# A change to a kernel

A Trainium2 kernel in raw Bass. Each change is traced through the code before it is run; then its result is given, and at the end why.

## The inputs

From the reference program:

~~~python
D_MODEL = 1024
BATCH = 1
SEQ = 256
DEPTH = 1
MEM_LEN = 256
POOL_WINDOWS = (2, 4, 8, 16)
N_POOL_GROUPS = 4
D_POOL = D_MODEL
POOL_GROUP = D_POOL // N_POOL_GROUPS
D_LRU = D_MODEL
N_LRU_HEADS = 4
LRU_BLOCK = D_LRU // N_LRU_HEADS
CONV_WIDTH = 4
RG_C = 8.0
N_XATTN_HEADS = 4
XATTN_HEAD_DIM = D_MODEL // N_XATTN_HEADS
N_EXPERTS = 32
TOP_K = 4
D_EXPERT = D_MODEL
SWIGLU_LIMIT = 7.0
SWIGLU_ALPHA = 1.702
EXPERT_BLOCK = 256
RMS_EPS = 1e-6
OFF_POOL = 0
OFF_LRU_X = OFF_POOL + D_POOL
OFF_LRU_Y = OFF_LRU_X + D_LRU
OFF_GATE_A = OFF_LRU_Y + D_LRU
OFF_GATE_B = OFF_GATE_A + D_MODEL
D_IN_TOTAL = OFF_GATE_B + D_MODEL
kernel_name = "hybrid_pool_rglru_xattn_moe"
~~~

The reference program's inputs, by name, type and shape:

~~~text
x: float32 [1, 256, 1024]
mem: float32 [1, 256, 1024]
norm_mix: float32 [1, 1024]
w_in: float32 [1, 1024, 5120]
w_pool_group: float32 [1, 4, 256, 256]
pool_scale: float32 [1, 1024]
w_pool_proj: float32 [1, 1024, 1024]
conv_w: float32 [1, 4, 1024]
conv_b: float32 [1, 1024]
lru_w_a: float32 [1, 4, 256, 256]
lru_b_a: float32 [1, 1024]
lru_w_x: float32 [1, 4, 256, 256]
lru_b_x: float32 [1, 1024]
lru_lambda: float32 [1, 1024]
w_lru_proj: float32 [1, 1024, 1024]
w_mix_out: float32 [1, 1024, 1024]
norm_xattn: float32 [1, 1024]
norm_mem: float32 [1, 1024]
w_q: float32 [1, 1024, 1024]
w_kv: float32 [1, 1024, 2048]
w_o: float32 [1, 1024, 1024]
norm_moe: float32 [1, 1024]
w_router: float32 [1, 1024, 32]
b_router: float32 [1, 32]
w_gate_up: float32 [1, 32, 1024, 2048]
b_gate_up: float32 [1, 32, 2048]
w_down: float32 [1, 32, 1024, 1024]
b_down: float32 [1, 32, 1024]
norm_final: float32 [1024]
~~~

## The kernel

This version passes the check below. Parts that the changes do not touch are left out, as marked.

~~~python
from contextlib import ExitStack
import concourse.bass as bass
from concourse import mybir
F32 = mybir.dt.float32
F32R = mybir.dt.float32r
BF16 = mybir.dt.bfloat16
I32 = mybir.dt.int32
U32 = mybir.dt.uint32
ALU = mybir.AluOpType
ACT = mybir.ActivationFunctionType
AX = mybir.AxisListType
P = 128
D = 1024
KT = D // P
T = 256
TT = T // P
HEADS = 4
HD = D // HEADS
WINDOWS = (2, 4, 8, 16)
PAD = max(WINDOWS)
CONV = 4
EPS = 1e-6
EXPERTS = 32
TOPK = 4
LIMIT = 7.0
ALPHA = 1.702
CHUNK = 2048
BANK = 512
SLOTS = 64
ROUNDS = T // SLOTS
GU_CHUNKS = KT
DN_CHUNKS = KT // 2
PER_EXPERT = GU_CHUNKS + DN_CHUNKS
RAW = 6
# ... lines 35 to 40 stand in the diff
NCOL = KT * (len(COLS) - 1 + CONV)
CONST = {}
_at = 0
for _name, _n in (("ident", P), ("fold", SLOTS), ("before", P), ("ones", P), ("iota", T), ("inv", len(WINDOWS) * PAD)):
# ... lines 45 to 47 left out
DENSE = {}
_at = 0
for _name, _n in (("k", 4), ("v", 4), ("lrux", 4), ("pool", 4), ("ra", 1), ("rx", 1), ("grp", 1), ("gelu", 4),
                  ("ga", 4), ("gb", 4), ("pp", 4), ("lp", 4), ("mix", 4), ("q", 4), ("o", 4)):
# ... lines 52 to 69 stand in the diff
    used, partial = [], 0
    names = list(DENSE)
    for i, name in enumerate(names):
        count = (DENSE[names[i + 1]] if i + 1 < len(names) else NDENSE) - DENSE[name]
        for j in range(count):
            if name in TOKEN_MAJOR and j < count - 1:
                partial += 1
                used.append(("chunk_used", partial))
            elif name in TOKEN_MAJOR or count == 1:
                used.append(("unit_done", UNIT[name] + 4))
# ... lines 80 to 85 stand in the diff
    sem = lambda name: ctx.enter_context(nc.semaphore(name))
# ... lines 87 to 103 stand in the diff
        rows = lambda s: s[:, 0:plain].rearrange("p (t d) -> p t d", d=D)
        padded = lambda s: s[:, 0:wide].rearrange("p (k t) -> p k t", t=PAD + T)
# ... lines 106 to 119 stand in the diff
        n16 = TT * D
        xpart = [v.rearrange("p (t d) -> p t d", d=D)
                 for v in (half[0][:, 0:n16], half[0][:, n16:2 * n16], half[1][:, 0:n16])]
        onehot = half[1][:, n16:n16 + TT * SLOTS].rearrange("p (t c) -> p t c", c=SLOTS)
        rest_rows = rows(s8)
        gated = s5[:, 0:2 * D]
        x32, h32 = (s6[:, i * D:(i + 1) * D].rearrange("p (k c) -> p k c", c=2 * SLOTS) for i in range(2))
        gate, up, sig, lin = (s8[:, BANK * i:BANK * (i + 1)].rearrange("p (k c) -> p k c", c=SLOTS) for i in range(4))
        dlow, drow = s7[0:SLOTS, 0:D], s7[0:SLOTS, D:2 * D]
# ... lines 129 to 135 stand in the diff
        def carve(n):
            at[0] += n
            assert at[0] <= 1000
# ... lines 139 to 142 left out
        logit, pick, rankp, gmat, rowid, roundid, tmp = (carve(TT * EXPERTS).rearrange("p (t e) -> p t e", e=EXPERTS)
# ... lines 144 to 149 left out
        idx8 = sb("idx8", [P, 8 * TT], U32)
        sloti = sb("sloti", [P, TOPK * TT], I32)
        pick16 = sb("pick16", [P, TT, EXPERTS], BF16)
        mat16 = sb("mat16", [P, 2, P], BF16)
# ... lines 154 to 170 stand in the diff
            return r * PER_ROUND + e * PER_EXPERT + (CHUNKS_0 - DN_CHUNKS + i)
        def place(i):
            return NDENSE - DN_CHUNKS + i
        def fills(r, e, i):
            return r * (PER_ROUND // RAW) + e * (PER_EXPERT // RAW) + (place(i) // RAW + 1)
        def needed_rounds(eng):
            eng.wait_ge(S["route_done"], 1)
            return eng.value_load(nround_i[0:1, 0:1], min_val=1, max_val=ROUNDS)
# ... lines 179 to 191 stand in the diff
                    .then_inc(loaded[place(i) % RAW], 16)
            def down_chunk(r, e, i, k):
                sp.wait_ge(S["chunk_used"], number(r, e, i) - (RAW - 1))
                rows2 = w_down[bass.ds((e - 1) * D + k * 2 * P, 2 * P), :]
                sp.dma_start(raw[:, place(i) % RAW, :].rearrange("p (f d) -> p f d", d=D),
                             rows2.rearrange("(f p) d -> p f d", p=P)).then_inc(loaded[place(i) % RAW], 16)
            for k in range(RAW):
                name, count = used[NDENSE - RAW + k]
                sp.wait_ge(S[name], count)
                sp.dma_start(raw[:, (NDENSE + k) % RAW, :], w_gate_up[k * P:(k + 1) * P, :])\
                    .then_inc(loaded[(NDENSE + k) % RAW], 16)
# ... lines 203 to 216 left out
            for t in range(TT):
                sp.wait_ge(S["result"], t + 1)
                sp.dma_start(out[t * P:(t + 1) * P, :], res[:, t, :]).then_inc(S["written"], 16)
# ... lines 220 to 230 stand in the diff
            with pool.Fori(0, n) as r:
                with pool.Fori(0, BLOCKS) as k:
                    done = r * BLOCKS + k + 1
# ... lines 234 to 237 left out
                    pool.sem_inc(S["drow_free"], 1)
# ... lines 239 to 243 left out
                    pool.wait_ge(gathered[j], (r + 1) * 16)
        @block.scalar
# ... lines 246 to 253 stand in the diff
                                         accum_out=ssum[:, 2 * n + t:2 * n + t + 1]).then_inc(S["squared"], 1)
                act.wait_ge(S["squared"], 2 * n + 2)
                nc.scalar.activation(root[:, 2 * n:2 * n + 2], ssum[:, 2 * n:2 * n + 2], ACT.Sqrt,
                                     scale=1.0 / D, bias=EPS).then_inc(S["rooted"], 1)
            def units(name, n, fn):
                for j in range(n):
                    u = UNIT[name] + j
# ... lines 261 to 277 stand in the diff
                        ins = nc.scalar.activation(dst[:, k, :], b[:, (k % 2) * T:(k % 2 + 1) * T], ACT.Sigmoid,
                                                   bias=p_(bias, k))
                        ins.then_inc(S["freed_act"] if k % 2 else S["act_seq"], 1)
                return fn
            units("ra", 4, logistic_gate(r_f, "lru_b_a"))
            act.wait_ge(S["pool_done"], 1)
# ... lines 284 to 308 stand in the diff
                    ins = nc.scalar.activation(prob[:, j, q, :], b[:, q * T:(q + 1) * T], ACT.Exp, scale=HD ** -0.5,
                                               bias=snegm[:, 2 * j + q:2 * j + q + 1],
                                               accum_out=ssm[:, 2 * j + q:2 * j + q + 1])
                    ins.then_inc(S["freed_act"] if q else S["act_seq"], 1)
# ... lines 313 to 318 stand in the diff
            nc.scalar.activation(xpart[0], xn_rows, ACT.Copy).then_inc(S["part_hi"], 1)
            for n in (1, 2):
                act.wait_ge(S["part_rest"], n)
                nc.scalar.activation(xpart[n], rest_rows, ACT.Copy).then_inc(S["part_hi"], 1)
            act.wait_ge(S["gate_in"], 1)
            for t in range(TT):
                nc.scalar.activation(gates[:, TOPK * t:TOPK * (t + 1)], top8[:, 8 * t:8 * t + TOPK], ACT.Exp,
                                     bias=negtop[:, t:t + 1], accum_out=gsum[:, t:t + 1]).then_inc(S["gate_exp"], 1)
            act.preload_act_table(ACT.Sigmoid)
            def split(r, e, i):
                act.wait_ge(loaded[place(i) % RAW], fills(r, e, i) * 16)
                act.wait_ge(S["chunk_used"], number(r, e, i) - (SPL - 1))
                nc.scalar.activation(whi[:, place(i) % SPL, :], raw[:, place(i) % RAW, 0:SPLIT], ACT.Copy)\
                    .then_inc(S["whi_ready"], 1)
            def x_high(r, e):
                act.wait_ge(S["x_ready"], r * BLOCKS + e + 1)
                nc.scalar.activation(xpair[:, :, 0:SLOTS], x32[:, :, 0:SLOTS], ACT.Copy).then_inc(S["xhi_ready"], 1)
# ... lines 336 to 345 left out
            def gate_sigmoid(count):
                act.wait_ge(S["gate_ready"], count)
# ... lines 348 to 389 left out
        def _(dve):
# ... lines 391 to 396 left out
            def units(name, n, fn):
                for j in range(n):
                    u = UNIT[name] + j
                    dve.wait_ge(S["unit_done"], u + 1)
                    fn(j, ps[:, u % 8, :])
            two = lambda b: b.rearrange("p (k t) -> p k t", t=T)
# ... lines 403 to 408 left out
            def gained(dst, gain):
                def fn(j, b):
                    V.tensor_scalar(dst[:, 2 * j, :], b[:, 0:T], p_(gain, 2 * j), None, ALU.mult)\
                        .then_inc(S["dve_seq"], 1)
                    seq[0] += 1
                    V.tensor_scalar(dst[:, 2 * j + 1, :], b[:, T:2 * T], p_(gain, 2 * j + 1), None, ALU.mult)\
                        .then_inc(S["freed_dve"], 1)
# ... lines 416 to 422 stand in the diff
            V.memset(u_pool[:, :, 0:PAD], 0.0).then_inc(S["pads_zero"], 1)
            V.tensor_copy(mat16[:, :, :], cst[:, CONST["before"][0]:CONST["ones"][1]].rearrange(
# ... lines 425 to 430 stand in the diff
            link(V.reciprocal(lam_s, lam_s))
            link(V.tensor_tensor(lam_s, lam_s, lam_y, ALU.mult))
            link(V.tensor_tensor(lam_z, lam_s, lam_s, ALU.mult))
            link(V.tensor_scalar(lam_p, lam_z, 1.0 / 19, None, ALU.mult))
            for odd in range(17, 1, -2):
                link(V.scalar_tensor_tensor(lam_p, lam_p, 1.0 / odd, lam_z, ALU.add, ALU.mult))
# ... lines 437 to 445 stand in the diff
            dve.wait_ge(S["freed_dve"], evacuated(UNIT["lrux"] + 3)[1])
            for tap in range(CONV):
                shift = PAD - (CONV - 1) + tap
# ... lines 449 to 464 left out
            dve.wait_ge(S["freed_act"], evacuated(UNIT["pool"] + 3)[1])
# ... lines 466 to 470 left out
            for g, w in enumerate(WINDOWS):
                src = (win_a, win_b)[g % 2]
# ... lines 473 to 477 left out
            dve.sem_inc(S["pool_done"], 1)
            def scaled(j, b):
                for k in (2 * j, 2 * j + 1):
                    V.tensor_scalar(pool_f[:, k, :], b[:, (k % 2) * T:(k % 2 + 1) * T], p_("pool_scale", k), None,
                                    ALU.mult).then_inc(S["freed_dve"] if k % 2 else S["dve_seq"], 1)
# ... lines 483 to 487 left out
            V.tensor_scalar(b_f, b_f, 0.0, None, ALU.min).then_inc(S["inner_done"], 1)
            dve.wait_ge(S["freed_act"], evacuated(UNIT["rx"] + 3)[1])
            dve.wait_ge(S["mult_done"], 1)
# ... lines 491 to 496 left out
            dve.wait_ge(S["freed_act"], evacuated(UNIT["gelu"] + 3)[1])
            link(V.tensor_tensor(gtmp_f, gelu_f, gelu_f, ALU.mult))
            link(V.tensor_scalar(gtmp_f, gtmp_f, 0.044715, 1.0, ALU.mult, ALU.add))
            V.tensor_tensor(gtmp_f, gtmp_f, gelu_f, ALU.mult).then_inc(S["gelu_arg"], 1)
            dve.wait_ge(S["scan_done"], KT)
# ... lines 502 to 511 stand in the diff
                dve.wait_ge(S["freed_dve"], evacuated(UNIT["lp"] + j)[1])
# ... lines 513 to 524 stand in the diff
                V.tensor_scalar(snegm[:, 2 * j:2 * j + 2], smax[:, 2 * j:2 * j + 2], -(HD ** -0.5), None, ALU.mult)\
                    .then_inc(S["rowmax"], 1)
            units("score", 4, maxima)
            for j in range(HEADS):
                dve.wait_ge(S["freed_act"], evacuated(UNIT["score"] + j)[1])
                dve.wait_ge(S["act_seq"], 8 + j + 1)
                link(V.reciprocal(srec[:, 2 * j:2 * j + 2], ssm[:, 2 * j:2 * j + 2]))
# ... lines 532 to 538 stand in the diff
            for n in range(2):
                dve.wait_ge(S["part_hi"], n + 1)
                V.tensor_tensor(rest_rows, (xn_rows, rest_rows)[n], xpart[n], ALU.subtract)\
                    .then_inc(S["part_rest"], 1)
            dve.wait_ge(S["in_router"], 48)
            u = UNIT["logit"]
            dve.wait_ge(S["unit_done"], u + 1)
            bias = router_b.unsqueeze(1).broadcast_to([P, TT, EXPERTS])
# ... lines 547 to 553 stand in the diff
                link(V.max_index(idx8[:, 8 * t:8 * t + 8], top8[:, 8 * t:8 * t + 8], logit[:, t, :]))
                link(V.tensor_scalar(negtop[:, t:t + 1], tops(top8, t, 0), -1.0, None, ALU.mult))
            dve.sem_inc(S["gate_in"], 1)
# ... lines 557 to 563 left out
            V.tensor_copy(pick16[:], pick).then_inc(S["picked"], 1)
            dve.wait_ge(S["gate_exp"], TT)
            link(V.reciprocal(grec, gsum))
            for t in range(TT):
                mine = gates[:, TOPK * t:TOPK * (t + 1)]
# ... lines 569 to 575 left out
            dve.sem_inc(S["gmat_done"], 1)
            u = UNIT["rank"]
            dve.wait_ge(S["unit_done"], u + 1)
            got = ps[:, u % 8, 0:3 * EXPERTS].rearrange("p (t e) -> p t e", e=EXPERTS)
            link(V.tensor_copy(rankp, got[:, 0:TT, :]))
            V.tensor_reduce(cntmax, got[:, TT, :], AX.X, ALU.max).then_inc(S["freed_dve"], 1)
            dve.wait_ge(S["freed_dve"], evacuated(u)[1])
# ... lines 583 to 589 left out
            dve.sem_inc(S["route_done"], 1)
# ... lines 591 to 605 left out
            dve.wait_ge(S["unit_done"], u + 1)
            V.tensor_copy(gT[:], ps[0:EXPERTS, u % 8, 0:T]).then_inc(S["freed_dve"], 1)
            units("bd", 4, onto_residual)
            def split(r, e, i):
                dve.wait_ge(S["whi_ready"], number(r, e, i) - (CHUNKS_0 - 1))
                V.tensor_tensor(wlo[:, place(i) % SPL, :], raw[:, place(i) % RAW, 0:SPLIT],
                                whi[:, place(i) % SPL, :].bitcast(F32), ALU.subtract).then_inc(S["wlo_ready"], 1)
# ... lines 613 to 617 left out
            gain = col[:, COL["norm_moe"]:COL["norm_moe"] + KT].unsqueeze(2).broadcast_to([P, KT, SLOTS])
            def x_whole(r, e):
                dve.wait_ge(S["sel_done"], r * BLOCKS + e + 1)
                V.tensor_tensor(x32[:, :, 0:SLOTS], ps[:, 6, :].rearrange("p (k c) -> p k c", c=SLOTS), gain,
                                ALU.mult).then_inc(S["x_ready"], 1)
            def x_low(r, e):
# ... lines 624 to 629 stand in the diff
                    b = bgu_sb[:, bass.ds(e, 1), KT * n:KT * (n + 1)].rearrange("p o k -> p (o k)").unsqueeze(2)
                    V.tensor_tensor(dst, ps[:, 6 + n, :].rearrange("p (k c) -> p k c", c=SLOTS),
                                    b.broadcast_to([P, KT, SLOTS]), ALU.add).then_inc(S[name], 1)
                dve.wait_ge(S["gate_biased"], count)
                V.tensor_scalar(gate, gate, LIMIT, None, ALU.min).then_inc(S["gate_ready"], 1)
            def swiglu(count):
                dve.wait_ge(S["up_biased"], count)
                V.tensor_scalar(up, up, LIMIT, -LIMIT, ALU.min, ALU.max).then_inc(S["up_ready"], 1)
                dve.wait_ge(S["up_ready"], count)
                dve.wait_ge(S["gate_ready"], count)
                V.scalar_tensor_tensor(lin, up, 1.0, gate, ALU.add, ALU.mult).then_inc(S["lin_ready"], 1)
                dve.wait_ge(S["lin_ready"], count)
                dve.wait_ge(S["sig_ready"], count)
                V.tensor_tensor(h32[:, :, 0:SLOTS], sig, lin, ALU.mult).then_inc(S["h_ready"], 1)
            def h_low(count):
                dve.wait_ge(S["hhi_ready"], count)
                V.tensor_tensor(hpair[:, :, SLOTS:], h32[:, :, 0:SLOTS], hpair[:, :, 0:SLOTS].bitcast(F32),
                                ALU.subtract).then_inc(S["hlo_ready"], 1)
# ... lines 648 to 654 left out
            dve.sem_inc(S["drow_ready"], 1)
# ... lines 656 to 707 left out
            dve.sem_inc(S["fin_sum"], 1)
            dve.wait_ge(S["in_fin"], 16)
# ... lines 710 to 715 left out
        def _(pe):
            def begin(u):
                if u >= 8:
                    eng, count = evacuated(u - 8)
                    pe.wait_ge(freed[eng], count)
                return ps[:, u % 8, :]
            def chunk(name, j):
                n = DENSE[name] + j
                pe.wait_ge(loaded[n % RAW], 16 * (n // RAW + 1))
                return raw[:, n % RAW, :]
            def transposed(name, src):
                for j in range(KT // 2):
                    b = begin(UNIT[name] + j)
                    for k in (2 * j, 2 * j + 1):
                        for t in range(TT):
# ... lines 731 to 757 stand in the diff
                w = chunk(name, 0).rearrange("p (h k n) -> p h k n", h=HEADS, k=2)
                for h in range(HEADS):
                    b = begin(UNIT[name] + h)
                    for n in range(2):
                        for k in range(2):
# ... lines 763 to 796 stand in the diff
                for q in range(TT):
                    for k in range(2):
                        last = nc.tensor.matmul(b[:, q * T:(q + 1) * T], q_f[:, 2 * h + k, q * P:(q + 1) * P],
                                                k_f[:, 2 * h + k, :], start=k == 0, stop=k == 1)
                last.then_inc(S["unit_done"], 1)
            for h in range(HEADS):
                pe.wait_ge(S["prob_done"], TT * (h + 1))
                b = begin(UNIT["pT"] + h)
                for m in range(TT):
                    for q in range(TT):
                        at = m * T + q * P
                        last = nc.tensor.transpose(b[:, at:at + P], prob[:, h, q, m * P:(m + 1) * P], ident)
                last.then_inc(S["unit_done"], 1)
            for h in range(HEADS):
                pe.wait_ge(S["freed_act"], evacuated(UNIT["pT"] + h)[1])
                b = begin(UNIT["oT"] + h)
                for n in range(2):
                    for m in range(TT):
                        at = h * HD + n * P
# ... lines 816 to 823 stand in the diff
            pe.wait_ge(S["freed_dve"], evacuated(UNIT["xnT"] + 3)[1])
            b = begin(UNIT["logit"])
            for t in range(TT):
                for k in range(KT):
                    last = nc.tensor.matmul(b[:, t * EXPERTS:(t + 1) * EXPERTS], xn_f[:, k, t * P:(t + 1) * P],
                                            router_w[:, k, :], start=k == 0, stop=k == KT - 1)
            last.then_inc(S["unit_done"], 1)
            pe.wait_ge(S["picked"], 1)
            b = begin(UNIT["rank"])
            lower, whole = mat16[:, 0, :], mat16[:, 1, :]
            for n, terms in enumerate((((lower, 0),), ((whole, 0), (lower, 1)), ((whole, 0), (whole, 1)))):
                for i, (m, t) in enumerate(terms):
                    last = nc.tensor.matmul(b[:, n * EXPERTS:(n + 1) * EXPERTS], m, pick16[:, t, :], start=i == 0,
                                            stop=i == len(terms) - 1)
            last.then_inc(S["unit_done"], 1)
            pe.wait_ge(S["gmat_done"], 1)
            b = begin(UNIT["gT"])
            for t in range(TT):
                last = nc.tensor.transpose(b[0:EXPERTS, t * P:(t + 1) * P], gmat[:, t, :], ident)
            last.then_inc(S["unit_done"], 1)
            pe.wait_ge(S["freed_dve"], evacuated(UNIT["gT"])[1])
            for i in range(4):
                b = begin(UNIT["bd"] + i)
                t, h = i // 2, i % 2
                nc.tensor.matmul(b, gT[:, t * P:(t + 1) * P], bdown_sb[:, h * BANK:(h + 1) * BANK], start=True,
                                 stop=True).then_inc(S["unit_done"], 1)
            def chunk_products(r, e, i, pair, whole32, tiles, bank, opens, closes):
                n = number(r, e, i) - CHUNKS_0
                pe.wait_ge(loaded[place(i) % RAW], fills(r, e, i) * 16)
                pe.wait_ge(S["whi_ready"], n + 1)
                pe.wait_ge(S["wlo_ready"], n + 1)
                for b in range(4):
# ... lines 856 to 858 left out
                    if b < 3:
                        cut = slice(b * BANK, (b + 1) * BANK)
# ... lines 861 to 871 left out
            def select(r, e):
                pe.wait_ge(S["onehot_ready"], (r * BLOCKS + e + 1) * TT)
                for k in range(KT):
                    for n in range(3):
                        for t in range(TT):
                            last = nc.tensor.matmul(ps[:, 6, k * SLOTS:(k + 1) * SLOTS],
# ... lines 878 to 890 left out
            def turn(r, e):
                pe.wait_ge(S["gated_out"], (r * EXPERTS + e) * 4 + 8)
                pe.wait_ge(S["x_ready"], r * BLOCKS + e + 2)
                for j in range(2 * KT):
                    last = nc.tensor.matmul(ps[:, 6 + j // KT, (j % KT) * SLOTS:(j % KT + 1) * SLOTS],
# ... lines 896 to 970 left out
~~~

## The check

Each version is built for the chip and then run in the instruction-level simulator with its race detector on. The run must end, and the outputs must be finite and agree with the reference within bounds. A version can fail by a data race, a semaphore race, a deadlock, NaN or inf, wrong values, a read of memory that it has not written, or a refusal by the build. The simulator fills memory that was never written with NaN and refuses most reads of bytes that still belong to an earlier tile.

## Change 1, to the kernel above

~~~diff
--- before.py
+++ after.py
@@ -35,6 +35,7 @@
 SPL = 4
 BLOCKS = EXPERTS + 1
 SPLIT = 3 * BANK
+DSPL = SPL * SPLIT // CHUNK
 COLS = ["norm_mix", "norm_mem", "norm_xattn", "norm_moe", "pool_scale", "conv_b", "lru_b_a", "lru_b_x",
         "lru_lambda", "conv_w"]
 COL = {name: KT * i for i, name in enumerate(COLS)}
@@ -52,18 +53,27 @@
     DENSE[_name] = _at
     _at += _n
 NDENSE = _at
+PER_HEAD = ("ra", "rx", "grp")
+SPLIT_CHUNKS = [n for n in range(NDENSE) if n not in [DENSE[name] for name in PER_HEAD]]
+OPERANDS = ("mem", "h", "pool", "lru", "merged", "xn", "attn")
 UNIT, EVAC = {}, []
-for _name, _n, _eng in (("memT", 4, "dve"), ("k", 4, "dve"), ("v", 4, "act"), ("xT", 4, "dve"), ("lrux", 4, "dve"),
+for _name, _n, _eng in (("memT", 4, "lo"), ("k", 4, "dve"), ("v", 4, "act"), ("xT", 4, "lo"), ("lrux", 4, "dve"),
                         ("pool", 4, "act"), ("ra", 4, "act"), ("rx", 4, "act"), ("grp", 4, "dve"),
                         ("gelu", 4, "act"), ("ga", 4, "act"), ("gb", 4, "act"), ("pp", 4, "dve"), ("lp", 4, "dve"),
-                        ("mix", 4, "dve"), ("x1T", 4, "dve"), ("q", 4, "dve"), ("score", 4, "act"), ("pT", 4, "act"),
-                        ("oT", 4, "dve"), ("o", 4, "dve"), ("xnT", 4, "dve"), ("logit", 1, "dve"), ("rank", 1, "dve"),
+                        ("mix", 4, "dve"), ("x1T", 4, "lo"), ("q", 4, "dve"), ("score", 4, "act"), ("pT", 4, "act"),
+                        ("oT", 4, "lo"), ("o", 4, "dve"), ("xnT", 4, "dve"), ("logit", 1, "dve"), ("rank", 1, "dve"),
                         ("gT", 1, "dve"), ("bd", 4, "dve")):
     UNIT[_name] = len(EVAC)
     EVAC += [_eng] * _n
 NUNIT = len(EVAC)
 def evacuated(unit):
+    if EVAC[unit] == "lo":
+        for name, operand in (("memT", "mem"), ("xT", "h"), ("x1T", "xn"), ("oT", "attn")):
+            if 0 <= unit - UNIT[name] < 4:
+                return "lo", split_tiles(operand, 2 * (unit - UNIT[name]) + 1)
     return EVAC[unit], EVAC[: unit + 1].count(EVAC[unit])
+def split_tiles(operand, k):
+    return KT * OPERANDS.index(operand) + k + 1
 TOKEN_MAJOR = ("v", "mix", "o")
 CHUNKS_0 = len(TOKEN_MAJOR) * (KT // 2 - 1)
 def dense_used():
@@ -80,6 +90,7 @@
             else:
                 used.append(("unit_done", UNIT[name] + j + 1))
     return used
+USED = dense_used()
 def build(nc, x, mem, cols, consts, dense, bgu, b_router, w_router, norm_final, w_gate_up, w_down, b_down, out):
     ctx = ExitStack()
     sb = lambda name, shape, dt=F32: ctx.enter_context(nc.sbuf_tensor(name, shape, dt))
@@ -87,17 +98,22 @@
     with ctx:
         scratch = nc.dram_tensor("expert_rows", (BLOCKS * SLOTS, D), F32, kind="Internal").ap()
         raw = sb("raw", [P, RAW, CHUNK])
-        whi = sb("whi", [P, SPL, SPLIT], F32R)
-        wlo = sb("wlo", [P, SPL, SPLIT], F32R)
-        xpair = sb("xpair", [P, KT, 2 * SLOTS], F32R)
-        hpair = sb("hpair", [P, KT, 2 * SLOTS], F32R)
+        whi_all = sb("whi", [P, SPL * SPLIT], F32R)
+        wlo_all = sb("wlo", [P, SPL * SPLIT], F32R)
+        whi, wlo = (w[:, :].rearrange("p (s c) -> p s c", c=SPLIT) for w in (whi_all, wlo_all))
+        dense_hi, dense_lo = (w[:, :].rearrange("p (s c) -> p s c", c=CHUNK) for w in (whi_all, wlo_all))
+        act_hi_all = sb("act_hi", [P, KT * T], F32R)
+        act_lo_all = sb("act_lo", [P, KT * T], F32R)
+        act_hi, act_lo = (a[:, :].rearrange("p (k t) -> p k t", t=T) for a in (act_hi_all, act_lo_all))
+        pair = lambda i: act_lo_all[:, i * D:(i + 1) * D].rearrange("p (k c) -> p k c", c=2 * SLOTS)
+        xpair, hpair = pair(0), pair(1)
         res = sb("res", [P, TT, D])
         cst = sb("cst", [P, NCONST])
         col = sb("col", [P, NCOL])
         bgu_sb = sb("bgu_sb", [P, EXPERTS, 2 * KT])
         wide = KT * (PAD + T)
         plain = KT * T
-        s0, s2, s3, s4, s7, s8, s9 = (sb(f"s{i}", [P, plain]) for i in (0, 2, 3, 4, 7, 8, 9))
+        s0, s2, s3, s7, s8, s9 = (sb(f"s{i}", [P, plain]) for i in (0, 2, 3, 7, 8, 9))
         s1, s5, s6 = (sb(f"s{i}", [P, wide]) for i in (1, 5, 6))
         ps = ctx.enter_context(nc.psum_tensor("ps", [P, 8, BANK], F32))
         feat = lambda s: s[:, 0:plain].rearrange("p (k t) -> p k t", t=T)
@@ -106,14 +122,15 @@
         c_ = lambda name: cst[:, CONST[name][0]:CONST[name][1]]
         p_ = lambda name, k: col[:, COL[name] + k:COL[name] + k + 1]
         ident, fold, iota = c_("ident"), c_("fold"), c_("iota")
-        mem_rows, mem_f, k_f, v_rows = rows(s0), feat(s1), feat(s2), rows(s3)
-        xs_rows, h_f = rows(s7), feat(s4)
+        mem_rows, k_f, v_rows = rows(s0), feat(s2), rows(s3)
+        xs_rows = rows(s7)
         u_lru, xr_f = padded(s1), feat(s0)
         u_pool, win_a, win_b, pool_f = padded(s5), padded(s1), padded(s6), feat(s7)
         r_f, i_f, a_f, b_f = feat(s8), feat(s6), feat(s1), feat(s5)
         hs_f, gelu_f, gtmp_f = feat(s8), feat(s9), feat(s0)
         siga_f, sigb_f, m_f = feat(s6), feat(s1), feat(s5)
-        xn_rows, xn_f, q_f, o_f = rows(s0), feat(s4), feat(s6), feat(s8)
+        xn_rows, q_f = rows(s0), feat(s6)
+        xn_f = feat(s8)
         prob = s1[:, 0:plain].rearrange("p (h q m) -> p h q m", h=HEADS, q=TT)
         probT = s5[:, 0:plain].rearrange("p (h m q) -> p h m q", h=HEADS, m=TT)
         half = [s[:, :].bitcast(BF16) for s in (s2, s3)]
@@ -129,7 +146,7 @@
         router_w = s9[:, 0:KT * EXPERTS].rearrange("p (k e) -> p k e", e=EXPERTS)
         router_b = s9[:, KT * EXPERTS:(KT + 1) * EXPERTS]
         bdown_sb = s9[0:EXPERTS, BANK:BANK + D]
-        fin_g = s4[:, 0:D]
+        fin_g = s9[:, 0:D]
         gather = [s[:, D * i:D * (i + 1)] for s in (s0, s1, s5, s8) for i in range(2)]
         router = sb("router", [P, 1000])
         at = [0]
@@ -154,17 +171,18 @@
         nround_i = sb("nround_i", [P, 1], I32)
         gT = sb("gT", [EXPERTS, T])
         loaded = [sem(f"loaded{i}") for i in range(RAW)]
-        names = """in_x in_mem in_cst in_router in_fin
+        names = """in_x in_mem in_cst in_bgu in_router in_fin
+            dense_hi_ready dense_lo_ready hi_done lo_done
             chunk_used unit_done freed_dve freed_act squared rooted normed dve_seq act_seq
             lam_abs lam_exp pads_zero xr_done pool_done decay_done inner_done mult_done scan_done
-            gelu_arg gelu_sig yb_done m_done rowmax prob_done part_hi part_rest
-            gate_in gate_exp picked gmat_done logits_read route_done
+            gelu_arg gelu_sig yb_done m_done lam_done rowmax prob_done part_hi part_rest
+            gate_in gate_exp picked gmat_done  route_done
             onehot_ready sel_done x_ready xhi_ready xlo_ready whi_ready wlo_ready gated_out turned
             gate_biased up_biased gate_ready up_ready lin_ready sig_ready h_ready hhi_ready hlo_ready
             dlow_out drow_ready stored drow_free weighed summed fin_sum fin_sq fin_root fin_rec result written""".split()
         S = {n: sem(n) for n in names}
         gathered = [sem(f"gathered{i}") for i in range(TT * TOPK)]
-        freed = {"dve": S["freed_dve"], "act": S["freed_act"]}
+        freed = {"dve": S["freed_dve"], "act": S["freed_act"], "lo": S["lo_done"]}
         block = ctx.enter_context(nc.Block())
         PER_ROUND = PER_EXPERT * EXPERTS
         def number(r, e, i):
@@ -179,13 +197,14 @@
         @block.sync
         def _(sp):
             sp.dma_start(mem_rows, mem.rearrange("(t p) d -> p t d", p=P)).then_inc(S["in_mem"], 16)
-            sp.dma_start(res[:], x.rearrange("(t p) d -> p t d", p=P)).then_inc(S["in_x"], 16)
-            used = dense_used()
+            used = USED
             for n in range(NDENSE):
                 if n >= RAW:
                     name, count = used[n - RAW]
                     sp.wait_ge(S[name], count)
                 sp.dma_start(raw[:, n % RAW, :], dense[n]).then_inc(loaded[n % RAW], 16)
+                if n == 1:
+                    sp.dma_start(res[:], x.rearrange("(t p) d -> p t d", p=P)).then_inc(S["in_x"], 16)
             def gate_up_chunk(r, e, i, k):
                 sp.wait_ge(S["chunk_used"], number(r, e, i) - (RAW - 1))
                 sp.dma_start(raw[:, place(i) % RAW, :], w_gate_up[bass.ds(e * D + k * P, P), :])\
@@ -220,11 +239,17 @@
             sp.wait_ge(S["written"], 16 * TT)
         @block.gpsimd
         def _(pool):
+            pool.dma_start(bgu_sb[:], bgu).then_inc(S["in_bgu"], 16)
+            for m, n in enumerate(SPLIT_CHUNKS):
+                pool.wait_ge(S["dense_hi_ready"], m + 1)
+                nc.gpsimd.tensor_tensor(dense_lo[:, m % DSPL, :], raw[:, n % RAW, :],
+                                        dense_hi[:, m % DSPL, :].bitcast(F32), ALU.subtract)\
+                    .then_inc(S["dense_lo_ready"], 1)
             pool.wait_ge(S["yb_done"], 1)
             pool.dma_start(router_w, w_router.rearrange("(k p) e -> p k e", p=P)).then_inc(S["in_router"], 16)
             pool.dma_start(router_b, b_router).then_inc(S["in_router"], 16)
             pool.dma_start(bdown_sb, b_down).then_inc(S["in_router"], 16)
-            pool.wait_ge(S["logits_read"], 1)
+            pool.wait_ge(S["freed_dve"], evacuated(NUNIT - 1)[1])
             pool.dma_start(fin_g, norm_final).then_inc(S["in_fin"], 16)
             pool.sem_inc(S["drow_free"], 1)
             n = needed_rounds(pool)
@@ -246,8 +271,6 @@
         def _(act):
             act.dma_start(cst[:], consts).then_inc(S["in_cst"], 16)
             act.dma_start(col[:], cols).then_inc(S["in_cst"], 16)
-            act.dma_start(bgu_sb[:], bgu).then_inc(S["in_cst"], 16)
-            act.wait_ge(S["in_cst"], 48)
             def squares(n, src, junk):
                 for t in range(TT):
                     nc.scalar.activation(junk[:, t, :], src[:, t, :], ACT.Square,
@@ -261,17 +284,57 @@
                     act.wait_ge(S["unit_done"], u + 1)
                     fn(j, ps[:, u % 8, :])
             two = lambda b: b.rearrange("p (k t) -> p k t", t=T)
+            next_split = [0]
+            def weights_after(name, j):
+                while next_split[0] < len(SPLIT_CHUNKS):
+                    m = next_split[0]
+                    if m >= DSPL:
+                        if SPLIT_CHUNKS[m - DSPL] > DENSE[name] + j:
+                            break
+                        who, count = USED[SPLIT_CHUNKS[m - DSPL]]
+                        act.wait_ge(S[who], count)
+                    elif m > j + DSPL:
+                        break
+                    n = SPLIT_CHUNKS[m]
+                    act.wait_ge(loaded[n % RAW], 16 * (n // RAW + 1))
+                    nc.scalar.activation(dense_hi[:, m % DSPL, :], raw[:, n % RAW, :], ACT.Copy)\
+                        .then_inc(S["dense_hi_ready"], 1)
+                    next_split[0] += 1
+            def high_from_psum(name, gain):
+                def fn(j, b):
+                    for k in (2 * j, 2 * j + 1):
+                        nc.scalar.activation(act_hi[:, k, :], b[:, (k % 2) * T:(k % 2 + 1) * T], ACT.Copy,
+                                             scale=p_(gain, k) if gain else 1.0).then_inc(S["hi_done"], 1)
+                units(name, 4, fn)
+            def high_of(src, j):
+                nc.scalar.activation(act_hi[:, 2 * j:2 * j + 2, :], src[:, 2 * j:2 * j + 2, :], ACT.Copy)\
+                    .then_inc(S["hi_done"], 2)
+            def evacuate(name, j, fn):
+                u = UNIT[name] + j
+                act.wait_ge(S["unit_done"], u + 1)
+                fn(j, ps[:, u % 8, :])
             act.wait_ge(S["in_mem"], 16)
-            squares(0, mem_rows, rows(s4))
+            squares(0, mem_rows, rows(s9))
+            weights_after("k", -3)
+            act.wait_ge(S["in_cst"], 32)
+            high_from_psum("memT", "norm_mem")
+            weights_after("k", 0)
             act.wait_ge(S["in_x"], 16)
             squares(1, res, xs_rows)
             act.wait_ge(S["lam_abs"], 1)
             nc.scalar.activation(lam_y, lam_mag, ACT.Exp, scale=-1.0).then_inc(S["lam_exp"], 1)
+            weights_after("k", 3)
+            weights_after("v", 2)
             units("v", 4, lambda j, b: nc.scalar.activation(
                 v_rows[:, j // 2, (j % 2) * BANK:(j % 2 + 1) * BANK], b, ACT.Copy).then_inc(S["freed_act"], 1))
+            high_from_psum("xT", "norm_mix")
+            weights_after("v", 3)
+            weights_after("lrux", 3)
             act.wait_ge(S["pads_zero"], 1)
-            units("pool", 4, lambda j, b: nc.scalar.activation(
-                u_pool[:, 2 * j:2 * j + 2, PAD:], two(b), ACT.Copy).then_inc(S["freed_act"], 1))
+            for j in range(4):
+                evacuate("pool", j, lambda j, b: nc.scalar.activation(
+                    u_pool[:, 2 * j:2 * j + 2, PAD:], two(b), ACT.Copy).then_inc(S["freed_act"], 1))
+                weights_after("pool", j)
             def logistic_gate(dst, bias):
                 def fn(j, b):
                     for k in (2 * j, 2 * j + 1):
@@ -284,25 +347,55 @@
             units("rx", 4, logistic_gate(i_f, "lru_b_x"))
             act.wait_ge(S["freed_act"], evacuated(UNIT["ra"] + 3)[1])
             act.wait_ge(S["act_seq"], 8)
+            act.wait_ge(S["lam_done"], 1)
             for k in range(KT):
                 nc.scalar.activation(a_f[:, k, :], r_f[:, k, :], ACT.Exp, scale=lam_c[:, k:k + 1])\
                     .then_inc(S["decay_done"], 1)
                 nc.scalar.activation(b_f[:, k, :], r_f[:, k, :], ACT.Tanh, scale=lam_c[:, k:k + 1])\
                     .then_inc(S["decay_done"], 1)
-            units("gelu", 4, lambda j, b: nc.scalar.activation(
-                gelu_f[:, 2 * j:2 * j + 2, :], two(b), ACT.Copy).then_inc(S["freed_act"], 1))
-            act.wait_ge(S["inner_done"], 1)
-            nc.scalar.activation(b_f, b_f, ACT.Sqrt, scale=-1.0).then_inc(S["mult_done"], 1)
+            for j in range(4):
+                evacuate("gelu", j, lambda j, b: nc.scalar.activation(
+                    gelu_f[:, 2 * j:2 * j + 2, :], two(b), ACT.Copy).then_inc(S["freed_act"], 1))
+                weights_after("gelu", j)
+                if j == 1:
+                    act.wait_ge(S["inner_done"], 1)
+                    nc.scalar.activation(b_f, b_f, ACT.Sqrt, scale=-1.0).then_inc(S["mult_done"], 1)
             act.wait_ge(S["scan_done"], KT)
-            units("ga", 4, lambda j, b: nc.scalar.activation(
-                siga_f[:, 2 * j:2 * j + 2, :], two(b), ACT.Sigmoid).then_inc(S["freed_act"], 1))
-            act.wait_ge(S["gelu_arg"], 1)
-            nc.scalar.activation(gtmp_f, gtmp_f, ACT.Sigmoid, scale=2.0 * 0.7978845608028654)\
-                .then_inc(S["gelu_sig"], 1)
-            units("gb", 4, lambda j, b: nc.scalar.activation(
-                sigb_f[:, 2 * j:2 * j + 2, :], two(b), ACT.Sigmoid).then_inc(S["freed_act"], 1))
+            for j in range(4):
+                evacuate("ga", j, lambda j, b: nc.scalar.activation(
+                    siga_f[:, 2 * j:2 * j + 2, :], two(b), ACT.Sigmoid).then_inc(S["freed_act"], 1))
+                weights_after("ga", j)
+                if j == 1:
+                    act.wait_ge(S["gelu_arg"], 1)
+                    nc.scalar.activation(gtmp_f, gtmp_f, ACT.Sigmoid, scale=2.0 * 0.7978845608028654)\
+                        .then_inc(S["gelu_sig"], 1)
+            act.wait_ge(S["freed_dve"], evacuated(UNIT["grp"] + 3)[1])
+            for j in range(4):
+                if j == 3:
+                    act.wait_ge(S["unit_done"], UNIT["gb"] + 4)
+                    for i in range(4):
+                        high_of(pool_f, i)
+                evacuate("gb", j, lambda j, b: nc.scalar.activation(
+                    sigb_f[:, 2 * j:2 * j + 2, :], two(b), ACT.Sigmoid).then_inc(S["freed_act"], 1))
+                weights_after("gb", j)
+            weights_after("pp", 2)
+            act.wait_ge(S["yb_done"], 1)
+            act.wait_ge(S["unit_done"], UNIT["pp"] + 4)
+            for j in range(4):
+                high_of(hs_f, j)
+            weights_after("pp", 3)
+            weights_after("lp", 2)
+            act.wait_ge(S["unit_done"], UNIT["lp"] + 4)
+            for j in range(4):
+                act.wait_ge(S["m_done"], j + 1)
+                high_of(m_f, j)
+            weights_after("lp", 3)
+            weights_after("mix", 2)
             act.wait_ge(S["freed_dve"], evacuated(UNIT["mix"] + 3)[1])
             squares(2, res, xn_rows)
+            weights_after("mix", 3)
+            high_from_psum("x1T", "norm_xattn")
+            weights_after("q", 3)
             def exps(j, b):
                 act.wait_ge(S["rowmax"], j + 1)
                 for q in range(TT):
@@ -313,6 +406,8 @@
             units("score", 4, exps)
             units("pT", 4, lambda j, b: nc.scalar.activation(
                 probT[:, j, :, :], b.rearrange("p (m q) -> p m q", q=T), ACT.Copy).then_inc(S["freed_act"], 1))
+            high_from_psum("oT", None)
+            weights_after("o", 3)
             act.wait_ge(S["freed_dve"], evacuated(UNIT["o"] + 3)[1])
             squares(3, res, xn_rows)
             act.wait_ge(S["normed"], 8)
@@ -416,7 +511,19 @@
                 return fn
             def copied(dst):
                 return lambda j, b: V.tensor_copy(dst[:, 2 * j:2 * j + 2, :], two(b)).then_inc(S["freed_dve"], 1)
-            dve.wait_ge(S["in_cst"], 48)
+            def low_from_psum(name, operand, gain):
+                def fn(j, b):
+                    dve.wait_ge(S["hi_done"], split_tiles(operand, 2 * j + 1))
+                    for k in (2 * j, 2 * j + 1):
+                        V.scalar_tensor_tensor(act_lo[:, k, :], b[:, (k % 2) * T:(k % 2 + 1) * T],
+                                               p_(gain, k) if gain else 1.0, act_hi[:, k, :].bitcast(F32), ALU.mult,
+                                               ALU.subtract).then_inc(S["lo_done"], 1)
+                units(name, 4, fn)
+            def low_of(src, operand, j):
+                dve.wait_ge(S["hi_done"], split_tiles(operand, 2 * j + 1))
+                V.tensor_tensor(act_lo[:, 2 * j:2 * j + 2, :], src[:, 2 * j:2 * j + 2, :],
+                                act_hi[:, 2 * j:2 * j + 2, :].bitcast(F32), ALU.subtract).then_inc(S["lo_done"], 2)
+            dve.wait_ge(S["in_cst"], 32)
             lam0 = col[:, COL["lru_lambda"]:COL["lru_lambda"] + KT]
             link(V.scalar_tensor_tensor(lam_mag, lam0, -1.0, lam0, ALU.mult, ALU.max))
             dve.sem_inc(S["lam_abs"], 1)
@@ -425,6 +532,7 @@
                 "p (a b) -> p a b", a=2)).then_inc(S["dve_seq"], 1)
             seq[0] += 1
             normalise(0, mem_rows, mem_rows)
+            low_from_psum("memT", "mem", "norm_mem")
             normalise(1, res, xs_rows)
             dve.wait_ge(S["lam_exp"], 1)
             link(V.tensor_scalar(lam_s, lam_y, 2.0, None, ALU.add))
@@ -437,9 +545,9 @@
             link(V.scalar_tensor_tensor(lam_p, lam_p, 1.0, lam_s, ALU.add, ALU.mult))
             link(V.tensor_scalar(lam_z, lam0, 0.0, 8.0, ALU.min, ALU.mult))
             link(V.scalar_tensor_tensor(lam_c, lam_p, -16.0, lam_z, ALU.mult, ALU.add))
-            units("memT", 4, gained(mem_f, "norm_mem"))
+            dve.sem_inc(S["lam_done"], 1)
             units("k", 4, copied(k_f))
-            units("xT", 4, gained(h_f, "norm_mix"))
+            low_from_psum("xT", "h", "norm_mix")
             link(V.memset(u_lru[:, :, 0:PAD], 0.0))
             units("lrux", 4, lambda j, b: V.tensor_copy(
                 u_lru[:, 2 * j:2 * j + 2, PAD:], two(b)).then_inc(S["freed_dve"], 1))
@@ -502,10 +610,14 @@
             link(V.tensor_tensor(hs_f, hs_f, gelu_f, ALU.mult))
             dve.wait_ge(S["gelu_sig"], 1)
             V.tensor_tensor(hs_f, hs_f, gtmp_f, ALU.mult).then_inc(S["yb_done"], 1)
+            for j in range(4):
+                low_of(pool_f, "pool", j)
             dve.wait_ge(S["freed_act"], evacuated(UNIT["gb"] + 3)[1])
             units("pp", 4, lambda j, b: V.tensor_tensor(
                 m_f[:, 2 * j:2 * j + 2, :], siga_f[:, 2 * j:2 * j + 2, :], two(b), ALU.mult)
                 .then_inc(S["freed_dve"], 1))
+            for j in range(4):
+                low_of(hs_f, "lru", j)
             def merge(j, b):
                 t2 = sigb_f[:, 2 * j:2 * j + 2, :]
                 V.tensor_tensor(t2, t2, two(b), ALU.mult).then_inc(S["freed_dve"], 1)
@@ -513,12 +625,14 @@
                 V.tensor_tensor(m_f[:, 2 * j:2 * j + 2, :], m_f[:, 2 * j:2 * j + 2, :], t2, ALU.add)\
                     .then_inc(S["m_done"], 1)
             units("lp", 4, merge)
+            for j in range(4):
+                low_of(m_f, "merged", j)
             def onto_residual(j, b):
                 part = res[:, j // 2, (j % 2) * BANK:(j % 2 + 1) * BANK]
                 V.tensor_tensor(part, part, b, ALU.add).then_inc(S["freed_dve"], 1)
             units("mix", 4, onto_residual)
             normalise(2, res, xn_rows)
-            units("x1T", 4, gained(xn_f, "norm_xattn"))
+            low_from_psum("x1T", "xn", "norm_xattn")
             units("q", 4, copied(q_f))
             def maxima(j, b):
                 link(V.tensor_reduce(smax[:, 2 * j:2 * j + 2], two(b), AX.X, ALU.max))
@@ -532,7 +646,7 @@
                 for q in range(TT):
                     V.tensor_scalar(prob[:, j, q, :], prob[:, j, q, :], srec[:, 2 * j + q:2 * j + q + 1], None,
                                     ALU.mult).then_inc(S["prob_done"], 1)
-            units("oT", 4, copied(o_f))
+            low_from_psum("oT", "attn", None)
             units("o", 4, onto_residual)
             normalise(3, res, xn_rows)
             units("xnT", 4, gained(xn_f, "norm_moe"))
@@ -547,7 +661,6 @@
             V.tensor_tensor(logit, ps[:, u % 8, 0:TT * EXPERTS].rearrange("p (t e) -> p t e", e=EXPERTS), bias, ALU.add)\
                 .then_inc(S["freed_dve"], 1)
             dve.wait_ge(S["freed_dve"], evacuated(u)[1])
-            dve.sem_inc(S["logits_read"], 1)
             tops = lambda v, t, j: v[:, 8 * t + j:8 * t + j + 1]
             for t in range(TT):
                 link(V.max(top8[:, 8 * t:8 * t + 8], logit[:, t, :]))
@@ -624,6 +737,7 @@
                 dve.wait_ge(S["xhi_ready"], r * BLOCKS + e + 1)
                 V.tensor_tensor(xpair[:, :, SLOTS:], x32[:, :, 0:SLOTS], xpair[:, :, 0:SLOTS].bitcast(F32),
                                 ALU.subtract).then_inc(S["xlo_ready"], 1)
+            dve.wait_ge(S["in_bgu"], 16)
             def add_bias(r, e, count):
                 dve.wait_ge(S["turned"], count)
                 for n, (dst, name) in enumerate(((gate, "gate_biased"), (up, "up_biased"))):
@@ -731,27 +845,46 @@
                             at = (k % 2) * T + t * P
                             last = nc.tensor.transpose(b[:, at:at + P], src[:, t, k * P:(k + 1) * P], ident)
                     last.then_inc(S["unit_done"], 1)
-            def feature_major(name, act_f):
+            def parts(name, j):
+                m = SPLIT_CHUNKS.index(DENSE[name] + j)
+                pe.wait_ge(S["dense_hi_ready"], m + 1)
+                pe.wait_ge(S["dense_lo_ready"], m + 1)
+                return dense_hi[:, m % DSPL, :], dense_lo[:, m % DSPL, :]
+            def tiles_ready(operand, k):
+                pe.wait_ge(S["hi_done"], split_tiles(operand, k))
+                pe.wait_ge(S["lo_done"], split_tiles(operand, k))
+            def feature_major(name, operand):
                 for j in range(KT // 2):
-                    w = chunk(name, j).rearrange("p (k n) -> p k n", n=2 * P)
+                    w_hi, w_lo = (w.rearrange("p (k n) -> p k n", n=2 * P) for w in parts(name, j))
                     b = begin(UNIT[name] + j)
                     for n in range(2):
+                        cut = slice(n * P, (n + 1) * P)
                         for k in range(KT):
-                            last = nc.tensor.matmul(b[:, n * T:(n + 1) * T], w[:, k, n * P:(n + 1) * P],
-                                                    act_f[:, k, :], start=k == 0, stop=k == KT - 1)
+                            if j == 0 and n == 0:
+                                tiles_ready(operand, k)
+                            o = b[:, n * T:(n + 1) * T]
+                            nc.tensor.matmul(o, w_hi[:, k, cut], act_hi[:, k, :], start=k == 0, stop=False)
+                            nc.tensor.matmul(o, w_hi[:, k, cut], act_lo[:, k, :], start=False, stop=False)
+                            last = nc.tensor.matmul(o, w_lo[:, k, cut], act_hi[:, k, :], start=False,
+                                                    stop=k == KT - 1)
                     last.then_inc(S["unit_done"], 1)
-            def token_major(name, act_f):
+            def token_major(name, operand):
                 banks = [begin(UNIT[name] + i) for i in range(4)]
                 for j in range(KT // 2):
-                    w = chunk(name, j).rearrange("p (k n) -> p k n", n=D)
+                    w_hi, w_lo = (w.rearrange("p (k n) -> p k n", n=D) for w in parts(name, j))
                     for kk in range(2):
                         k = 2 * j + kk
-                        for i, b in enumerate(banks):
-                            t, h = i // 2, i % 2
-                            last = nc.tensor.matmul(b, act_f[:, k, t * P:(t + 1) * P], w[:, kk, h * BANK:(h + 1) * BANK],
-                                                    start=k == 0, stop=k == KT - 1)
-                            if k == KT - 1:
-                                last.then_inc(S["unit_done"], 1)
+                        tiles_ready(operand, k)
+                        for t in range(TT):
+                            mine = slice(t * P, (t + 1) * P)
+                            for h in range(2):
+                                b, cut = banks[2 * t + h], slice(h * BANK, (h + 1) * BANK)
+                                nc.tensor.matmul(b, act_hi[:, k, mine], w_hi[:, kk, cut], start=k == 0, stop=False)
+                                nc.tensor.matmul(b, act_hi[:, k, mine], w_lo[:, kk, cut], start=False, stop=False)
+                                last = nc.tensor.matmul(b, act_lo[:, k, mine], w_hi[:, kk, cut], start=False,
+                                                        stop=k == KT - 1)
+                                if k == KT - 1:
+                                    last.then_inc(S["unit_done"], 1)
                     if j < KT // 2 - 1:
                         last.then_inc(S["chunk_used"], 1)
             def per_head(name, act_f):
@@ -763,34 +896,28 @@
                             last = nc.tensor.matmul(b[:, n * T:(n + 1) * T], w[:, h, k, n * P:(n + 1) * P],
                                                     act_f[:, 2 * h + k, :], start=k == 0, stop=k == 1)
                     last.then_inc(S["unit_done"], 1)
-            pe.wait_ge(S["in_cst"], 48)
+            pe.wait_ge(S["in_cst"], 32)
             pe.wait_ge(S["normed"], 2)
             transposed("memT", mem_rows)
-            pe.wait_ge(S["freed_dve"], evacuated(UNIT["memT"] + 3)[1])
-            feature_major("k", mem_f)
-            token_major("v", mem_f)
+            feature_major("k", "mem")
+            token_major("v", "mem")
             pe.wait_ge(S["normed"], 4)
             transposed("xT", xs_rows)
-            pe.wait_ge(S["freed_dve"], evacuated(UNIT["xT"] + 3)[1])
-            feature_major("lrux", h_f)
-            feature_major("pool", h_f)
+            feature_major("lrux", "h")
+            feature_major("pool", "h")
             pe.wait_ge(S["xr_done"], KT)
             per_head("ra", xr_f)
             per_head("rx", xr_f)
             pe.wait_ge(S["pool_done"], 1)
             per_head("grp", pool_f)
             for name in ("gelu", "ga", "gb"):
-                feature_major(name, h_f)
-            pe.wait_ge(S["freed_dve"], evacuated(UNIT["grp"] + 3)[1])
-            feature_major("pp", pool_f)
-            pe.wait_ge(S["yb_done"], 1)
-            feature_major("lp", hs_f)
-            pe.wait_ge(S["m_done"], 4)
-            token_major("mix", m_f)
+                feature_major(name, "h")
+            feature_major("pp", "pool")
+            feature_major("lp", "lru")
+            token_major("mix", "merged")
             pe.wait_ge(S["normed"], 6)
             transposed("x1T", xn_rows)
-            pe.wait_ge(S["freed_dve"], evacuated(UNIT["x1T"] + 3)[1])
-            feature_major("q", xn_f)
+            feature_major("q", "xn")
             pe.wait_ge(S["freed_dve"], evacuated(UNIT["q"] + 3)[1])
             for h in range(HEADS):
                 b = begin(UNIT["score"] + h)
@@ -816,8 +943,7 @@
                         last = nc.tensor.matmul(b[:, n * T:(n + 1) * T], v_rows[:, m, at:at + P], probT[:, h, m, :],
                                                 start=m == 0, stop=m == TT - 1)
                 last.then_inc(S["unit_done"], 1)
-            pe.wait_ge(S["freed_dve"], evacuated(UNIT["oT"] + 3)[1])
-            token_major("o", o_f)
+            token_major("o", "attn")
             pe.wait_ge(S["normed"], 8)
             transposed("xnT", xn_rows)
             pe.wait_ge(S["in_router"], 48)
~~~

### Trace

1. Hunks in order.
- Constants: `DSPL = SPL * SPLIT // CHUNK` = 4*1536//2048 = 3.
- `EVAC`: memT, xT, x1T, oT become "lo"; `split_tiles`, `SPLIT_CHUNKS` and `USED` are new.
- Buffers: flat `whi_all`/`wlo_all` with two views each; new `act_hi`, `act_lo`; `xpair`, `hpair` become views of `act_lo`; s4 is gone.
- Aliases: `xn_f = feat(s8)`, `fin_g = s9[:, 0:D]`; `mem_f`, `h_f`, `o_f` removed.
- Semaphores: six added, `logits_read` removed.
- Sync: the x load moves behind dense chunk 1.
- GpSimd: loads `bgu_sb`, writes `dense_lo`, and has a new wait before `fin_g`.
- ScalarE: `weights_after`, `high_from_psum`, `high_of`; reordered evacuations.
- VectorE: `low_from_psum`, `low_of`, `lam_done`, an `in_bgu` wait.
- TensorE: three products per dense tile; waits move into `parts` and `tiles_ready`.

2. Space. Removed per partition: s4 2048*4 = 8192 bytes, xpair and hpair 8*128*4 = 4096 each, total 16384. Added: act_hi and act_lo 8*256*4 = 8192 each, total 16384. Growth is nil. Both flat weight tensors keep 6144 elements, which is 4 slots of 1536 or 3 of 2048.

3. Does a dense slot get overwritten while still read? For m=3, ScalarE waits `USED[SPLIT_CHUNKS[0]]`, which is unit_done k+1 = 5. That product needed `dense_lo_ready` 1, so GpSimd had finished with slot 0 too. GpSimd writes slot 0 of dense_lo only after `dense_hi_ready` 4, which follows the same wait. `raw` reuse rests on the same unit_done. GpSimd has only SBUF operands, which the Trainium skill's PSUM page requires of it. The slots are safe.

4. Does `weights_after` stop ScalarE for ever?
- First trip, `("k", -3)`: m=0 passes, m=1 > 0 breaks. `("k", 0)`: m=1 and 2, then m=3 waits unit_done 5. TensorE needs memT high (just issued), memT low from VectorE, and m=0 from GpSimd. All can finish.
- Middle trip, `("pool", 1)`: m=16 is chunk 19 (gelu), waiting pool+2 done and a load that needs used[13], the same unit.
- gb: chunk 30 is m=27 and is split at `("gb", 0)`, before the j=3 wait on gb+4. Its banks need gelu's evacuation, already done.
- Last: m=46 is split at `("q", 3)`; m=47 waits o's first chunk_used, after `high_from_psum("oT", None)`. Nothing circular appears.

5. Do the operand counts match the order? ScalarE increments hi_done 8 per operand in the order mem, h, pool, lru, merged, xn, attn, which is `OPERANDS`; the pairs in `high_of` add 2. Totals reach 56. `low_of` and `low_from_psum` follow the same order. Bank reuse of memT unit 0 asks lo_done 2, both halves. The counts close.

6. Is act_hi overwritten under a reader? The pool operand is written after unit_done gb+4, the last reader of h. lru follows pp+4, merged follows lp+4. xn and attn wait on transposes that TensorE issues after mix and q. VectorE's low read of the old operand precedes TensorE's lo_done wait. act_lo is written after hi_done of the new operand. Closed by those waits.

7. `fin_g` on s9: bytes of router_w (columns 0-255), router_b (256-287) and part of bdown (512-1535). GpSimd waits `evacuated(NUNIT - 1)[1]`, the last bd unit, after logit, bias and bd have all read. Junk of `squares(0, ...)` on s9 precedes gelu_f on ScalarE and is waited through `squared`. Safe.

8. `xn_f = feat(s8)`: who else holds s8? `r_f`, `hs_f` and, on an unchanged line, `rest_rows = rows(s8)`. Both are s8 columns 0-2047, so xn_f and rest_rows are the same 8 KiB per partition. Earlier users close: hs_f is last read by `high_of`/`low_of` before lp's first unit ends, and lp is finished before xnT.

9. Suspicion: does rest_rows overwrite xn_f while the router still reads it? VectorE runs `units("xnT", 4, gained(xn_f, "norm_moe"))`, and directly after it:
`dve.wait_ge(S["part_hi"], n + 1)`
`V.tensor_tensor(rest_rows, (xn_rows, rest_rows)[n], xpart[n], ALU.subtract)`.
For n=0 the wait is part_hi 1. ScalarE posts it from `nc.scalar.activation(xpart[0], xn_rows, ACT.Copy)`, which follows `act.wait_ge(S["normed"], 8)`. That chain contains no logit product; xn_rows is complete before the xnT transposes even start.

10. The reader: TensorE waits `evacuated(UNIT["xnT"] + 3)` on freed_dve, then for t in 0..1 and k in 0..7 issues `nc.tensor.matmul(..., xn_f[:, k, t * P:(t + 1) * P], router_w[:, k, :], ...)`, 16 products over all of s8. Only the last increments unit_done. VectorE waits on that, `dve.wait_ge(S["unit_done"], u + 1)`, after both rest_rows writes. So the writes and the 16 reads are unordered.

11. Could another semaphore supply the order? n=1 waits part_hi 2, posted by ScalarE after `part_rest` 1, a loop between ScalarE and VectorE only. The in_router wait on VectorE comes after the loop and counts DMAs. The Trainium skill's overview says engines run in parallel and unsynced access to the same memory is a hazard. The last xnT evacuation releases TensorE and VectorE together, so the overlap is immediate: row-ordered residues replace feature-ordered xn during the logit products. Previously xn_f was in s4, which rest_rows did not touch.

12. Remaining places. `bgu_sb` is read behind `in_bgu` 16, before add_bias. `lam_c` is read behind `lam_done`, sent after the last chained link. xpair and hpair in act_lo are first written after routing, beyond the last o product. Dense slots against the expert `split`: ScalarE has passed the freed_dve wait on o+3. The x load is covered by `in_x`. These close.

13. Forecast: the aliasing of xn_f with rest_rows in s8 is a write after read with no semaphore between VectorE and TensorE, present on every schedule. Wrong logits could follow, but the race detector should meet the unordered pair first. No hang or build refusal was found before it. The increment by 2 in `high_of` is the smaller doubt: the skill's overview names compute increments of 1, without stating a refusal. A data race is expected.

Verdict before the run: it fails with a data race (chance of passing: 4 in 100).

### Result

The version failed with a data race.

~~~text
RaceCondition: Single-core race (core 0)
WRITE(s8) without proper synchronization with prior op WRITE(s8) which is DVE instruction #200, but this WRITE is only synchronized with DVE instructions through #199.
Prior Instruction I-1547 : DVE TensorScalarPtr wait:S[unit_done]>=85 out=[dt.float32@s8_set:[[2048, 128], [1, 256]]] in=[dt.float32@ps_set+2048:[[4096, 128], [1, 256]], dt.float32@col_set+24:[[104, 128], [1, 1]]] op0=AluOpType.mult reverse0=False op1=AluOpType.bypass reverse1=False apply_transpose=False is_tensor_scalar_addr=False is_scalar_tensor_tensor=False is_tensor_tensor_scan=False negate_second_output=False  update:S[dve_seq]++1
Current Instruction I-1559 : DVE TensorTensor wait:S[part_hi]>=1 out=[dt.float32@s8_set:[[2048, 128], [1, 2048]]] in=[dt.float32@s0_set:[[2048, 128], [1, 2048]], dt.bfloat16@s2_set:[[4096, 128], [1, 2048]]] op=AluOpType.subtract  update:S[part_rest]++1
~~~

## Trying a fix

Steps 8 to 11 found that `xn_f` and `rest_rows` share s8. The message pairs the first xnT write of `xn_f` (I-1547, unit_done>=85) with the first write of `rest_rows` (I-1559, part_hi>=1), both in s8. The live tiles need separate bytes; s7 has been idle since `pool_f` was split.

~~~diff
--- before.py
+++ after.py
@@ -131,5 +131,5 @@
         siga_f, sigb_f, m_f = feat(s6), feat(s1), feat(s5)
         xn_rows, q_f = rows(s0), feat(s6)
-        xn_f = feat(s8)
+        xn_f = feat(s7)
         prob = s1[:, 0:plain].rearrange("p (h q m) -> p h q m", h=HEADS, q=TT)
         probT = s5[:, 0:plain].rearrange("p (h m q) -> p h m q", h=HEADS, m=TT)
~~~

The s7 reads of `pool_f` end before TensorE's pp products, long before xnT. The next printed tiles there, `dlow` and `drow`, belong to the expert phase, after VectorE has waited for the logit product. `rest_rows` stays in s8, and no space is added. The risk is a left-out user of s7, or a later fault that this race hid, in the `fin_g` load into s9 or the reuse of `act_lo`; neither shows in the printed waits. Chance of passing: 87 in 100.

The patched version passed the check.

The run confirms that the named race is gone and that none which it hid shows in the simulator; it was not run on a chip. `feat(s7)` cures the fault: it adds no wait and gives up neither an overlap nor a part of the change. The forecast's "end before TensorE's pp products" is false: in the first pp unit, `tiles_ready` waits tile by tile, so the first products can run while later tiles of `pool_f` are read.

## Why change 1 failed

The rule that decides the case comes from the message: the detector does not take issue order on VectorE as order between its own writes. The message counts the first xnT write of `xn_f` as #200 and the later write as ordered only through #199: ScalarE posts `part_hi` 1 after its wait for `normed` 8, which comes before xnT. Before the change `xn_f` lay in s4, disjoint from `rest_rows`.

A chip would likely be harmed (not run): the logit reads carry the hazard that steps 9 to 11 found.

The trace in hindsight. Steps 8 to 10 decided it.

Step 13 expects the detector to meet the "write after read with no semaphore between VectorE and TensorE"; the message names two VectorE writes. Steps 9 to 11 never tested that pair, though the read hazard they found is real in the code.

Step 11, "releases TensorE and VectorE together": only TensorE waits for the last xnT evacuation. VectorE waits for `part_hi`, which may have come earlier; the hazard remains.

Step 6, "xn and attn wait on transposes": attn waits on the oT units, which are matmuls of `v_rows` and `probT`; the order still holds.

The patched version settles for the simulator the increment by 2 in `high_of`, the dense slots and the split order. It lacks the logit-read hazard, since `rest_rows` stays in s8. Step 12 leans on left-out lines for the order of the expert loop; the counts of step 5 can all be read in the diff. Step 8's list of names over s8 leaves out `gate`, `up`, `sig`, `lin` and the `gather` slices, which belong to later stages and are not the pair reported.

To carry over. When a removed buffer sends a tensor to another one, list every other name over the new bytes, unchanged lines included, and find a wait between the tensor's writes and reads and the next write there, including writes by the same VectorE.
